# A change to a kernel

A Trainium2 kernel in Tile for eight cores. Each change is traced through the code before it is run; then its result is given, and at the end why.

## The inputs

From the reference program:

~~~python
D_MODEL = 1024
BATCH = 1
SEQ = 512
DEPTH = 2
HEAD_DIM = 128
N_MEM_TOK = 256
MEM_HEADS = 4
MEM_W = MEM_HEADS * HEAD_DIM
A_GROUPS = ((128, 1), (512, 4), (2048, 16))
N_A_GROUPS = len(A_GROUPS)
A_HEADS = 8
A_W = A_HEADS * HEAD_DIM
B_Q_HEADS = 8
B_KV_HEADS = 2
B_GROUP = B_Q_HEADS // B_KV_HEADS
B_W = B_Q_HEADS * HEAD_DIM
B_KV_W = B_KV_HEADS * HEAD_DIM
MIX_W = A_W
BRANCH_W = MIX_W + MEM_W
IN_A = 3 * N_A_GROUPS * A_W + MEM_W + BRANCH_W
IN_B = B_W + 2 * B_KV_W + MEM_W + BRANCH_W
ROPE_THETA = 500000.0
ROT_DIM_A = HEAD_DIM // 4
AXIAL_THETA = 10000.0
GRID_W = 64
Q_BLOCK = 128
EPS = 1e-6
N_A = (DEPTH + 1) // 2
N_B = DEPTH // 2
kernel_name = 'hybrid_dilated_axial_gqa_encoder'
_drawn_inputs = setup_float32
def setup_float32(seed: int = 0) -> dict:
    key = jax.random.key(0)
    ks = jax.random.split(key, 16)
    nrm = jax.random.normal
    f32 = jnp.float32
    return {
        'x': nrm(ks[0], (BATCH, SEQ, D_MODEL), f32),
        'mem': nrm(ks[1], (BATCH, N_MEM_TOK, D_MODEL), f32),
        'norm_g': 1.0 + 0.01 * nrm(ks[2], (DEPTH, D_MODEL), f32),
        'mem_norm_g': 1.0 + 0.01 * nrm(ks[3], (DEPTH, D_MODEL), f32),
        'w_mem_kv': nrm(ks[4], (DEPTH, D_MODEL, 2 * MEM_W), f32) * D_MODEL ** -0.5,
        'mem_qn_g': 1.0 + 0.01 * nrm(ks[5], (DEPTH, HEAD_DIM), f32),
        'mem_kn_g': 1.0 + 0.01 * nrm(ks[6], (DEPTH, HEAD_DIM), f32),
        'w_out': nrm(ks[7], (DEPTH, BRANCH_W, D_MODEL), f32) * BRANCH_W ** -0.5,
        'w_in_a': nrm(ks[8], (N_A, D_MODEL, IN_A), f32) * D_MODEL ** -0.5,
        'qn_a': 1.0 + 0.01 * nrm(ks[9], (N_A, N_A_GROUPS, HEAD_DIM), f32),
        'kn_a': 1.0 + 0.01 * nrm(ks[10], (N_A, N_A_GROUPS, HEAD_DIM), f32),
        'w_in_b': nrm(ks[11], (N_B, D_MODEL, IN_B), f32) * D_MODEL ** -0.5,
        'qn_b': 1.0 + 0.01 * nrm(ks[12], (N_B, HEAD_DIM), f32),
        'kn_b': 1.0 + 0.01 * nrm(ks[13], (N_B, HEAD_DIM), f32),
    }
def setup_float32(seed=0):
    import zlib
    import numpy as np
    out = dict(_drawn_inputs(seed))
    spreads = {}
    factors = {'norm_g': 8.0,
     'mem_norm_g': 8.0,
     'mem_qn_g': 8.0,
     'mem_kn_g': 8.0,
     'qn_a': 8.0,
     'kn_a': 8.0,
     'qn_b': 8.0,
     'kn_b': 8.0}
    for name, (base, spread) in spreads.items():
        noise = np.random.default_rng([zlib.crc32(name.encode()), seed]).standard_normal(out[name].shape)
        drawn = base * np.exp(spread * noise) if base else spread * noise
        out[name] = __import__('jax').numpy.asarray(drawn.astype(out[name].dtype))
    for name, factor in factors.items():
        out[name] = (out[name] * factor).astype(out[name].dtype)
    return out
def setup_inputs():
    return {k: jnp.asarray(v).astype(jnp.bfloat16) for k, v in setup_float32(0).items()}
~~~

## The kernel

This version passes the check below.

~~~python
import numpy as np
import concourse.bass as bass
from concourse import mybir
BF = mybir.dt.bfloat16
F32 = mybir.dt.float32
FR = mybir.dt.float32r
FH = mybir.dt.float16
AF = mybir.ActivationFunctionType
ALU = mybir.AluOpType
AX = mybir.AxisListType
RG = [list(range(8))]
EPS = 1e-6
NEG = -1e30
QS = 128.0 ** -0.5
def input_shard_spec():
    return {}
def _bf16(a):
    import ml_dtypes
    return np.ascontiguousarray(np.asarray(a, np.float32).astype(ml_dtypes.bfloat16))
def _angles(pos, dim, theta):
    inv = theta ** (-np.arange(0, dim, 2, dtype=np.float32) / np.float32(dim))
    return pos.astype(np.float32)[:, None] * inv[None, :].astype(np.float32)
def _tables():
    S = 512
    pos = np.arange(S)
    ang = _angles(pos, 32, 500000.0)
    c, s = np.cos(ang), np.sin(ang)
    ca = np.concatenate([c, c], 1).reshape(4, 128, 32).transpose(1, 0, 2)
    sa = np.concatenate([-s, s], 1).reshape(4, 128, 32).transpose(1, 0, 2)
    ropeA = np.stack([ca, sa], 1).reshape(128, 2 * 4 * 32)
    row = pos // 64
    col = pos % 64
    ab = np.concatenate([_angles(row, 64, 10000.0), _angles(col, 64, 10000.0)], 1)
    c, s = np.cos(ab), np.sin(ab)
    ropeB = np.concatenate([c, c, -s, s], 1)
    p = np.arange(128)
    eye = np.eye(128)
    k = np.arange(516)
    m1 = np.where(np.abs(4 * p[:, None] + 3 - k[None]) <= 64, 0, NEG)
    m2 = np.where(np.abs(p[:, None] - p[None]) <= 64, 0, NEG)
    m3 = np.where((p[:, None] - p[None]) % 4 == 0, 0, NEG)
    qq = np.arange(256)
    rel = qq[None] - p[:, None]
    mt = np.where((rel >= 0) & (rel <= 128), 0, NEG)
    gmul = np.zeros((128, 12))
    gadd = np.zeros((128, 12))
    hi = (p >= 32).astype(np.float32)
    for g in range(3):
        gmul[:, g] = hi * QS
        gadd[:, g] = (1 - hi) * QS
        gmul[:, 3 + g] = hi
        gadd[:, 3 + g] = 1 - hi
    gmul[:, 6:8] = QS
    gmul[:, 8:10] = 1.0
    f32 = np.concatenate([ropeA, gmul, gadd], 1).astype(np.float32)
    bf = _bf16(np.concatenate([eye, np.ones((128, 128)), m2, m3, mt, m1], 1))
    return f32, bf, ropeB.astype(np.float32)
def kernel(tc, ins, outs):
    nc = tc.nc
    PE, ACT, DVE, POOL, SP = nc.tensor, nc.scalar, nc.vector, nc.gpsimd, nc.sync
    x, mem, out = ins["x"], ins["mem"], outs[0]
    f32, bfc, ropeB = _tables()
    c32d = nc.inline_tensor(f32, name="c_f32")
    cbfd = nc.inline_tensor(bfc, name="c_bf")
    rbd = nc.inline_tensor(ropeB, name="c_ropeb")
    with tc.sbuf_pool(name="sb", bufs=1) as sb, tc.psum_pool(name="ps", bufs=1) as pp, tc.manual_schedule():
        def psum(tag, bufs, dt=F32, w=512):
            return pp.tile([128, w], dt, name=tag, tag=tag, bufs=bufs)
        onesh = sb.tile([128, 128], FH, name="onesh")
        zh = sb.tile([128, 512], FH, name="zh")
        DVE.memset(zh[:], 0.0)
        DVE.memset(onesh[:], 1.0)
        spin_ = psum("o", 1)
        def spin(n, w=512, t=None):
            t = spin_ if t is None else t
            for _ in range(n):
                PE.matmul(t[:, 0:w], onesh[:], zh[:, 0:w], start=True, stop=True, skip_group_check=True)
        spin(8)
        ACT.preload_act_table_set("natural_log_exp_and_others")
        pid_s = SP.partition_id()
        pid_g = POOL.partition_id()
        xt = sb.tile([128, 4, 1024], BF, name="xt", tag="xt")
        cbf = sb.tile([128, 768], BF, name="cbf")
        gv1 = sb.tile([16, 128], BF, name="gv1")
        gva = sb.tile([6, 128], BF, name="gva")
        gvb = sb.tile([22, 128], BF, name="gvb")
        c32 = sb.tile([128, 280], F32, name="c32")
        cbfm = sb.tile([128, 516], BF, name="cbfm")
        memt = sb.tile([128, 2, 1024], BF, name="memt")
        rb = sb.tile([128, 256], F32, name="rb")
        xo = sb.tile([128, 512], BF, name="xo")
        ACT.dma_start(out=cbf[:, 0:256], in_=cbfd[:, 0:256])
        ACT.dma_start(out=gv1[:], in_=ins["norm_g"].rearrange("l (j p) -> (l j) p", p=128))
        POOL.dma_start(out=gva[0:3, :], in_=ins["qn_a"][0])
        POOL.dma_start(out=gva[3:6, :], in_=ins["kn_a"][0])
        ident = cbf[:, 0:128]
        ones = cbf[:, 128:256]
        mk2, mk3, mkt = cbf[:, 256:384], cbf[:, 384:512], cbf[:, 512:768]
        mk1 = lambda d: cbfm[:, 3 - d:515 - d]
        ropeA = c32[:, 0:256]
        gmul, gadd = c32[:, 256:268], c32[:, 268:280]
        wa = ins["w_in_a"][0].rearrange("(j p) c -> p j c", p=128)
        wk0 = ins["w_mem_kv"][0].rearrange("(j p) c -> p j c", p=128)
        wk1 = ins["w_mem_kv"][1].rearrange("(j p) c -> p j c", p=128)
        wbd = ins["w_in_b"][0].rearrange("(h j p) c -> p h j c", h=2, p=128)
        def load_pair(src3, c0, c1):
            st_ = sb.tile([128, 2, 8, 128], BF, name="stg", tag="stg", bufs=3)
            SP.dma_start(out=st_[:, 0], in_=src3[:, :, bass.ds(c0, 128)])
            SP.dma_start(out=st_[:, 1], in_=src3[:, :, bass.ds(c1, 128)])
            return st_
        def cast(dst, st_, engs=(POOL, POOL)):
            for u in range(2):
                (engs[u].copy if engs[u] is ACT else engs[u].tensor_copy)(dst[:, :, u * 128:u * 128 + 128], st_[:, u])
        def load_wb(name, lo, hi, **kw):
            t = sb.tile([128, 2, 4, hi - lo], BF, name=name, **kw)
            for h in range(2):
                SP.dma_start(out=t[:, h], in_=wbd[:, h, :, lo:hi])
            return t
        wqk_ = sb.tile([128, 3, 8, 256], FR, name="wqk", tag="big")
        wqk = [wqk_[:, g] for g in range(3)]
        wv_ = sb.tile([128, 3, 8, 256], FR, name="wv3", tag="big2")
        wvg, wv23 = wv_[:, 0], wv_[:, 1]
        wmm = sb.tile([128, 8, 256], FR, name="wmm")
        wkv1 = sb.tile([128, 2, 8, 128], BF, name="wkv1")
        hm = (pid_s // 2) * 128
        own = pid_s * 128
        SP.dma_start(out=xt[:, 0, :], in_=x[0, 0:128, :])
        st0 = load_pair(wa, own, own + 3072)
        SP.dma_start(out=xt[:, 1, :], in_=x[0, 128:256, :])
        SP.dma_start(out=c32[:], in_=c32d[:, :])
        for i in range(2, 4):
            SP.dma_start(out=xt[:, i, :], in_=x[0, i * 128:(i + 1) * 128, :])
        st1 = load_pair(wa, own + 1024, own + 4096)
        for r0, r1, ap in ((0, 16, ins["mem_norm_g"].rearrange("l (j p) -> (l j) p", p=128)),
                           (16, 18, ins["mem_qn_g"][:, :]), (18, 20, ins["mem_kn_g"][:, :]),
                           (20, 21, ins["qn_b"][:, :]), (21, 22, ins["kn_b"][:, :])):
            POOL.dma_start(out=gvb[r0:r1, :], in_=ap)
        kvg16 = sb.tile([128, 8, 256], FH, name="kvg16")
        yg = sb.tile([128, 8, 64], FH, name="yg")
        ymg = sb.tile([128, 8, 64], FH, name="ymg")
        KT = sb.tile([128, 2, 8, 64], FH, name="KT")
        VB = sb.tile([128, 4, 256], FH, name="VB")
        col = tc.collective(replica_groups=RG, shared_outs=[kvg16[:], yg[:], ymg[:], KT[:], VB[:]], sems=4)
        cc = col.__enter__()
        sem_kv, sem_ym, sem_y, sem_b = cc.sems
        ones32 = sb.tile([128, 2], F32, name="ones32")
        POOL.memset(ones32[:], 1.0)
        idh = sb.tile([128, 128], FH, name="idh")
        id32 = sb.tile([128, 128], F32, name="id32")
        pair_ = sb.tile([128, 2, 64], F32, name="pair")
        ident32 = id32[:]
        ng32 = sb.tile([128, 2, 8], F32, name="ng32")
        mg32 = sb.tile([128, 2, 8], F32, name="mg32")
        gg = sb.tile([128, 12], F32, name="gg")
        gbr = sb.tile([128, 448], F32, name="gbr")
        TA = sb.tile([128, 4, 3, 2, 32], F32, name="TA", tag="TA")
        TB = sb.tile([128, 4, 3, 2, 32], F32, name="TB", tag="TB")
        DVE.tensor_copy(id32[:], ident)
        DVE.tensor_copy(idh[:], ident)
        gt1 = psum("tr", 2, BF, 1024)
        PE.transpose(gt1[:, 0:16], gv1[:], ident[0:16, 0:16])
        DVE.tensor_copy(ng32[:].rearrange("p a b -> p (a b)"), gt1[:, 0:16])
        junk = sb.tile([128, 1024], BF, name="junk")
        ss = sb.tile([128, 8], F32, name="ss")
        rr = sb.tile([128, 8], F32, name="rr")
        er = sb.tile([128, 8], F32, name="er")
        lnr = sb.tile([128, 8], F32, name="lnr")
        xgT = sb.tile([128, 8, 512], FR, name="xgT", tag="x16")
        def stats(lo, hi):
            DVE.tensor_scalar(ss[:, lo:hi], ss[:, lo:hi], 1.0 / 1024, EPS, op0=ALU.mult, op1=ALU.add)
            ACT.activation(lnr[:, lo:hi], ss[:, lo:hi], AF.Ln)
            ACT.activation(rr[:, lo:hi], lnr[:, lo:hi], AF.Exp, scale=-0.5)
            DVE.tensor_scalar(er[:, lo:hi], ss[:, lo:hi], EPS, None, op0=ALU.mult)
        def xtile(i):
            for jh in range(2):
                t = psum("tr", 2, BF, 1024)
                for j in range(4):
                    c = (jh * 4 + j) * 128
                    PE.transpose(t[:, j * 128:(j + 1) * 128], xt[:, i, c:c + 128], ident)
                DVE.tensor_tensor(xgT[:, jh * 4:jh * 4 + 4, i * 128:(i + 1) * 128],
                                  t[:, 0:512].rearrange("p (a b) -> p a b", a=4),
                                  ng32[:, 0, jh * 4:jh * 4 + 4].unsqueeze(2).broadcast_to([128, 4, 128]), op=ALU.mult)
        def xsq(i):
            ACT.activation(junk[:], xt[:, i, :], AF.Square, accum_out=ss[:, i:i + 1])
        qT = [sb.tile([128, 512], FR, name=f"qT{g}", tag=f"qT{g}") for g in range(3)]
        kT = [sb.tile([128, 512], FR, name=f"kT{g}", tag=f"kT{g}") for g in range(3)]
        def rstd(dst, src, eps_ap, sc=1.0 / 128):
            DVE.scalar_tensor_tensor(dst, src, sc, eps_ap, op0=ALU.mult, op1=ALU.add)
            ACT.activation(dst, dst, AF.Ln)
            ACT.activation(dst, dst, AF.Exp, scale=-0.5)
        def qk_half(g, tp, t, ps):
            i = tp * 2 + t
            for j in range(8):
                PE.matmul(ps[:, t * 256:t * 256 + 256], xgT[:, j, i * 128:(i + 1) * 128], wqk[g][:, j, :],
                          start=(j == 0), stop=(j == 7))
        def qk_mm(g, tp):
            ps = psum("pj", 3)
            for t in range(2):
                qk_half(g, tp, t, ps)
            return ps
        def qk_sq(ps):
            sq = sb.tile([128, 4], F32, name="sq", tag="sq", bufs=2)
            for u in range(4):
                ACT.activation(junk[:, 0:128], ps[:, u * 128:u * 128 + 128], AF.Square, accum_out=sq[:, u:u + 1])
            return sq
        def qk_rstd(tp, sq):
            rq = sb.tile([128, 4], F32, name="rq", tag="rq", bufs=2)
            rstd(rq[:].rearrange("p (a b) -> p a b", a=2), sq[:].rearrange("p (a b) -> p a b", a=2),
                 er[:, tp * 2:tp * 2 + 2].unsqueeze(2).broadcast_to([128, 2, 2]))
            return rq
        def qk_rope(g, tp, ps, rq):
            qk = sb.tile([128, 2, 2, 128], F32, name="qk", tag="qk", bufs=3)
            DVE.tensor_tensor(qk[:].rearrange("p a b c -> p (a b) c"), ps[:].rearrange("p (a c) -> p a c", a=4),
                              rq[:].unsqueeze(2).broadcast_to([128, 4, 128]), op=ALU.mult)
            r1 = sb.tile([128, 2, 2, 32], F32, name="r1", tag="r1", bufs=2)
            r2 = sb.tile([128, 2, 2, 32], F32, name="r2", tag="r2", bufs=2)
            DVE.tensor_tensor(r1[:], qk[:, :, :, 0:32], TA[:, tp * 2:tp * 2 + 2, g], op=ALU.mult)
            for hf in range(2):
                DVE.tensor_tensor(r2[:, :, :, 16 * hf:16 * hf + 16], qk[:, :, :, 16 - 16 * hf:32 - 16 * hf],
                                  TB[:, tp * 2:tp * 2 + 2, g, :, 16 * hf:16 * hf + 16], op=ALU.mult)
            DVE.tensor_tensor(qk[:, :, :, 0:32], r1[:], r2[:], op=ALU.add)
            return qk
        def qk_tr(g, tp, qk):
            tq = psum("tr", 2)
            for u in range(2):
                for t in range(2):
                    PE.transpose(tq[:, u * 256 + t * 128:u * 256 + t * 128 + 128], qk[:, t, u, :], ident32)
            return tq
        def qk_out(g, tp, tq):
            DVE.tensor_scalar(kT[g][:, tp * 256:tp * 256 + 256], tq[:, 256:512], gg[:, 3 + g:4 + g], None, op0=ALU.mult)
            ACT.activation(qT[g][:, tp * 256:tp * 256 + 256], tq[:, 0:256], AF.Copy, scale=gg[:, g:g + 1])
        cA = ropeA.rearrange("p (s t e) -> p s t e", s=2, t=4)
        g6 = gbr[:, 0:192].rearrange("p (a e) -> p a e", a=6)
        TAv, TBv = TA[:].rearrange("p t g q e -> p t (g q) e"), TB[:].rearrange("p t g q e -> p t (g q) e")
        def tables(lo, hi):
            n = hi - lo
            DVE.tensor_tensor(TAv[:, :, lo:hi], cA[:, 0].unsqueeze(2).broadcast_to([128, 4, n, 32]), g6[:, lo:hi].unsqueeze(1).broadcast_to([128, 4, n, 32]), op=ALU.mult)
            for hf in range(2):
                DVE.tensor_tensor(TBv[:, :, lo:hi, 16 * hf:16 * hf + 16], cA[:, 1, :, 16 * hf:16 * hf + 16].unsqueeze(2).broadcast_to([128, 4, n, 16]),
                                  g6[:, lo:hi, 16 - 16 * hf:32 - 16 * hf].unsqueeze(1).broadcast_to([128, 4, n, 16]), op=ALU.mult)
        xtile(0)
        xsq(0)
        spin(4)
        POOL.tensor_copy(wqk[0][:, :, 0:128], st0[:, 0])
        ACT.copy(wqk[0][:, 0:4, 128:256], st0[:, 1, 0:4])
        DVE.tensor_copy(wqk[0][:, 4:6, 128:256], st0[:, 1, 4:6])
        POOL.tensor_copy(wqk[0][:, 6:8, 128:256], st0[:, 1, 6:8])
        xtile(1)
        xsq(1)
        ps00 = psum("pj", 3)
        qk_half(0, 0, 0, ps00)
        xtile(2)
        xsq(2)
        qk_half(0, 0, 1, ps00)
        gt = psum("tr", 2, BF, 1024)
        PE.transpose(gt[:, 0:6], gva[:], ident[0:6, 0:6])
        bp = psum("tr", 2)
        for r in range(3):
            for qk in range(2):
                PE.matmul(bp[:, (r * 2 + qk) * 32:(r * 2 + qk) * 32 + 32], ident[0:6, qk * 3 + r:1 + qk * 3 + r].broadcast_to([6, 128]), gva[:, 0:32], start=True, stop=True)
        DVE.tensor_tensor(gg[:, 0:6], gt[:, 0:6], gmul[:, 0:6], op=ALU.mult)
        DVE.tensor_tensor(gg[:, 0:6], gg[:, 0:6], gadd[:, 0:6], op=ALU.add)
        DVE.tensor_copy(gbr[:, 0:192], bp[:, 0:192])
        xsq(3)
        stats(0, 4)
        xtile(3)
        st2 = load_pair(wa, own + 2048, own + 5120)
        cast(wqk[1], st1)
        ACT.dma_start(out=cbf[:, 256:768], in_=cbfd[:, 256:768])
        ACT.dma_start(out=cbfm[:], in_=cbfd[:, 768:1284])
        stv1 = load_pair(wa, own + 6144, own + 9728)
        sq = qk_sq(ps00)
        rq = qk_rstd(0, sq)
        tables(0, 2)
        q00 = qk_rope(0, 0, ps00, rq)
        ps = qk_mm(0, 1)
        sq = qk_sq(ps)
        tables(2, 6)
        rq = qk_rstd(1, sq)
        q01 = qk_rope(0, 1, ps, rq)
        cast(wqk[2], st2)
        stv2 = load_pair(wa, own + 7168, own + 8192)
        for i in range(2):
            hh = pid_s % 2 if i == 0 else 1 - pid_s % 2
            SP.dma_start(out=memt[:, i, :], in_=mem[0, bass.ds(hh * 128, 128), :])
        def step(g, tp, old):
            ps = qk_mm(g, tp)
            tq = qk_tr(*old)
            sq = qk_sq(ps)
            rq = qk_rstd(tp, sq)
            qk_out(old[0], old[1], tq)
            return qk_rope(g, tp, ps, rq)
        q10 = step(1, 0, (0, 0, q00))
        cast(wvg, stv1)
        dsel = sb.tile([128, 4, 128], F32, name="dsel", tag="dsel")
        POOL.tensor_tensor(dsel[:], ident32.unsqueeze(1).broadcast_to([128, 4, 128]),
                           rr[:, 0:4].unsqueeze(2).broadcast_to([128, 4, 128]), op=ALU.mult)
        half = pid_g % 2
        xm = sb.tile([128, 8, 256], FR, name="xm", tag="xt")
        rm = sb.tile([128, 2], F32, name="rm")
        em = sb.tile([128, 2], F32, name="em")
        q11 = step(1, 1, (0, 1, q01))
        stk0 = load_pair(wk0, hm, hm + 512)
        POOL.tensor_copy(xm[:], xgT[:, :, bass.ds(half * 256, 256)])
        POOL.tensor_copy(rm[:], rr[:, bass.ds(half * 2, 2)])
        POOL.tensor_copy(em[:], er[:, bass.ds(half * 2, 2)])
        cast(wv23, stv2)
        SP.dma_start(out=wkv1[:, 0], in_=wk1[:, :, bass.ds(hm, 128)])
        SP.dma_start(out=wkv1[:, 1], in_=wk1[:, :, bass.ds(hm + 512, 128)])
        rres = sb.tile([128, 4], F32, name="rres")
        q20 = step(2, 0, (1, 0, q10))
        rp = psum("tr", 2)
        for d in range(4):
            for i in range(4):
                PE.matmul(rp[32 * i:32 * i + 32, d:d + 1], dsel[:, i, d::4], ones32[:, 0:1],
                          start=True, stop=True, skip_group_check=True, tile_position=(0, 32 * i))
        DVE.tensor_copy(rres[:], rp[:, 0:4])
        stmm = load_pair(wa, hm + 9216, hm + 10752)
        q21 = step(2, 1, (1, 1, q11))
        wbkv = load_wb("wbkv", 1024, 1536)
        vg = sb.tile([128, 4, 256], FH, name="vg", tag="v1")
        v23 = sb.tile([128, 4, 256], FH, name="v23")
        def v_half(i, ps, u):
            o_ = (i % 2) * 256
            for j in range(8):
                lt = xgT[:, j, i::4] if u else xgT[:, j, i * 128:(i + 1) * 128]
                PE.matmul(ps[:, o_:o_ + 256], lt, (wv23 if u else wvg)[:, j, :], start=(j == 0), stop=(j == 7))
        def va_evac(i, ps, eng):
            if eng is ACT:
                for t in range(2):
                    ACT.activation(vg[:, i + t, :], ps[:, t * 256:t * 256 + 256], AF.Copy, scale=rr[:, i + t:i + t + 1])
            else:
                DVE.tensor_tensor(vg[:, i:i + 2, :], ps[:].rearrange("p (a b) -> p a b", a=2),
                                  rr[:, i:i + 2].unsqueeze(2).broadcast_to([128, 2, 256]), op=ALU.mult)
        def vb_evac(i, ps):
            o_ = (i % 2) * 256
            ACT.activation(v23[:, i, :], ps[:, o_:o_ + 256], AF.Copy, scale=rres[:, i:i + 1])
        def sig_a(g_ap, tmp_tag, shape):
            e = sb.tile(shape, F32, name="sgm_" + tmp_tag, tag={"a": "sga", "m": "sgm"}[tmp_tag])
            DVE.tensor_scalar(e[:], g_ap, -1.0, 40.0, op0=ALU.mult, op1=ALU.min)
            return e
        def sig_b(e):
            ACT.activation(e[:], e[:], AF.Exp)
            ACT.activation(e[:], e[:], AF.Ln, bias=1.0)
            ACT.activation(e[:], e[:], AF.Exp, scale=-1.0)
        nM = sb.tile([128, 4], F32, name="nM")
        nM2 = sb.tile([128, 4, 2], F32, name="nM2")
        D = sb.tile([128, 128, 4], BF, name="D", tag="D")
        def smax(d):
            S1 = psum("S", 2)
            PE.matmul(S1[:], ident, mk1(d), start=True, stop=False)
            PE.matmul(S1[:], qT[0][:, d::4], kT[0][:], start=False, stop=True)
            DVE.tensor_reduce(nM2[:, d, 0:1], S1[:], axis=AX.X, op=ALU.max)
            S2 = psum("S", 2)
            PE.matmul(S2[:, 0:256], ident, cbf[:, 256:512], start=True, stop=False, skip_group_check=True)
            for g in (1, 2):
                PE.matmul(S2[:, (g - 1) * 128:g * 128], qT[g][:, d::4], kT[g][:, d::4], start=False, stop=True, skip_group_check=True)
            DVE.tensor_reduce(nM2[:, d, 1:2], S2[:, 0:256], axis=AX.X, op=ALU.max)
            DVE.tensor_reduce(nM[:, d:d + 1], nM2[:, d, :], axis=AX.X, op=ALU.max, negate=True)
            DVE.tensor_scalar(D[:, :, d], ident, nM[:, d:d + 1], None, op0=ALU.mult)
        gsT = sb.tile([128, 512], FH, name="gsT", tag="gsT")
        gs = sb.tile([128, 4, 128], FH, name="gs", tag="gs")
        mT0 = sb.tile([128, 8, 256], FR, name="mT0", tag="mT")
        mT1 = sb.tile([128, 8, 128], FH, name="mT1")
        k0 = sb.tile([128, 256], FR, name="k0")
        v0 = sb.tile([128, 2, 128], FH, name="v0")
        kv16 = sb.tile([128, 2, 128], FH, name="kv16")
        mraw = sb.tile([128, 2, 8, 128], BF, name="mraw", tag="PT")
        def mem_tr(i):
            for jh in range(2):
                t = psum("tr", 2, BF, 1024)
                for j in range(4):
                    c = (jh * 4 + j) * 128
                    PE.transpose(t[:, j * 128:(j + 1) * 128], memt[:, i, c:c + 128], ident)
                ACT.copy(mraw[:, i, jh * 4:jh * 4 + 4, :], t[:, 0:512].rearrange("p (a b) -> p a b", a=4))
        def mem_gain(i):
            for l in ((1, 0) if i == 0 else (0,)):
                d_ = mT1[:] if l else mT0[:, :, i * 128:i * 128 + 128]
                POOL.tensor_tensor(d_, mraw[:, i], mg32[:, l, :].unsqueeze(2).broadcast_to([128, 8, 128]), op=ALU.mult)
        def mkv_mm(l, i, ps):
            for j in range(8):
                if l:
                    for u in range(2):
                        PE.matmul(ps[:, u * 128:u * 128 + 128], mT1[:, j, :], wkv1[:, u, j, :], start=(j == 0 and u == 0), stop=(j == 7), skip_group_check=True)
                else:
                    PE.matmul(ps[:, 0:256], mT0[:, j, i * 128:i * 128 + 128], wv_[:, 2, j, :], start=(j == 0), stop=(j == 7))
        def mkv_evac(l, i, ps):
            sq = sb.tile([128, 4], F32, name="sq", tag="sq", bufs=2)
            ACT.activation(junk[:, 0:128], ps[:, 0:128], AF.Square, accum_out=sq[:, 0:1])
            rq = sb.tile([128, 4], F32, name="rq", tag="rq", bufs=2)
            rstd(rq[:, 0:1], sq[:, 0:1], er[:, 4 + i:5 + i])
            km = sb.tile([128, 128], F32, name="km", tag="km", bufs=2)
            DVE.tensor_scalar(km[:], ps[:, 0:128], rq[:, 0:1], None, op0=ALU.mult)
            ACT.activation(kv16[:, 1, :] if l else v0[:, i, :], ps[:, 128:256], AF.Copy, scale=rr[:, 4 + i:5 + i])
            return km
        def mkv_tr(l, i, km):
            tq = psum("tr", 2)
            PE.transpose(tq[:, 0:128], km[:], ident32)
            DVE.tensor_scalar(kv16[:, 0, :] if l else k0[:, i * 128:i * 128 + 128], tq[:, 0:128], gg[:, 8 + l:9 + l], None, op0=ALU.mult)
        pa = psum("pj", 3)
        v_half(0, pa, 0)
        v_half(1, pa, 0)
        gt = psum("tr", 2, BF, 1024)
        PE.transpose(gt[:, 0:22], gvb[:], ident[0:22, 0:22])
        tq = qk_tr(2, 0, q20)
        cast(wv_[:, 2], stk0)
        va_evac(0, pa, ACT)
        DVE.tensor_copy(mg32[:].rearrange("p a b -> p (a b)"), gt[:, 0:16])
        DVE.tensor_tensor(gg[:, 6:12], gt[:, 16:22], gmul[:, 6:12], op=ALU.mult)
        qk_out(2, 0, tq)
        mem_tr(0)
        mem_gain(0)
        pa = psum("pj", 3)
        v_half(2, pa, 0)
        v_half(3, pa, 0)
        tq = qk_tr(2, 1, q21)
        qk_out(2, 1, tq)
        mem_tr(1)
        cast(wmm, stmm)
        mem_gain(1)
        va_evac(2, pa, DVE)
        bp = psum("tr", 2)
        for qk in range(2):
            PE.matmul(bp[:, qk * 128:128 + qk * 128], ident[0:22, 20 + qk:21 + qk].broadcast_to([22, 128]), gvb[:], start=True, stop=True)
        smax(0)
        ACT.copy(gbr[:, 192:448], bp[:, 0:256])
        ACT.activation(junk[:], memt[:, 0, :], AF.Square, accum_out=ss[:, 4:5])
        pb = psum("pj", 3)
        v_half(0, pb, 1)
        smax(1)
        ACT.activation(junk[:], memt[:, 1, :], AF.Square, accum_out=ss[:, 5:6])
        v_half(1, pb, 1)
        vb_evac(0, pb)
        vb_evac(1, pb)
        ea = sig_a(vg[:, :, 128:256], "a", [128, 4, 128])
        sig_b(ea)
        smax(2)
        pb = psum("pj", 3)
        v_half(2, pb, 1)
        smax(3)
        v_half(3, pb, 1)
        stats(4, 6)
        DVE.tensor_tensor(gs[:], ea[:], vg[:, :, 128:256], op=ALU.mult)
        vb_evac(2, pb)
        vb_evac(3, pb)
        pq = psum("pj", 3)
        for t in range(2):
            for j in range(8):
                PE.matmul(pq[:, t * 256:t * 256 + 256], xm[:, j, t * 128:(t + 1) * 128], wmm[:, j, :], start=(j == 0), stop=(j == 7))
        Df = D[:].rearrange("p l d -> p (l d)")
        wo0 = sb.tile([128, 12, 1024], BF, name="wo0", tag="big")
        SP.dma_start(out=wo0[:], in_=ins["w_out"][0].rearrange("(j p) c -> p j c", p=128))
        for h in range(2):
            SP.dma_start(out=rb[64 * h:64 * h + 64, :], in_=rbd[bass.ds(pid_s * 64, 64), :])
            SP.dma_start(out=xo[64 * h:64 * h + 64, :], in_=x[0, bass.ds(pid_s * 64, 64), 512 * h:512 * h + 512])
        wbq = load_wb("wbq", 0, 1024, tag="x16")
        gsm = sb.tile([128, 2, 128], FH, name="gsm")
        gsmT = sb.tile([128, 256], FH, name="gsmT")
        qmT = sb.tile([128, 256], FR, name="qmT")
        PT = sb.tile([128, 4, 512], FH, name="PT", tag="PT")
        oT = spin_
        dn = psum("pj", 3)
        def st_mm(i):
            st = psum("pj", 3)
            lo = 64 if i == 0 else 0
            hi = 192 if i == 3 else 256
            q0 = 128 * i - 64
            PE.matmul(st[:, lo:hi], ident, mkt[:, lo:hi], start=True, stop=False, skip_group_check=True)
            PE.matmul(st[:, lo:hi], ones, Df[:, q0 + lo:q0 + hi], start=False, stop=False, skip_group_check=True)
            PE.matmul(st[:, lo:hi], kT[0][:, i * 128:(i + 1) * 128], qT[0][:, q0 + lo:q0 + hi], start=False, stop=True, skip_group_check=True)
            PE.matmul(st[:, 256:512], ident, cbf[:, 256:512], start=True, stop=False, skip_group_check=True)
            for g in (1, 2):
                o_ = 256 + (g - 1) * 128
                PE.matmul(st[:, o_:o_ + 128], ones, Df[:, i::4], start=False, stop=False, skip_group_check=True)
                PE.matmul(st[:, o_:o_ + 128], kT[g][:, i::4], qT[g][:, i::4], start=False, stop=True, skip_group_check=True)
            ACT.activation(PT[:, i, lo:512 if hi == 256 else hi], st[:, lo:512 if hi == 256 else hi], AF.Exp)
            if hi != 256:
                ACT.activation(PT[:, i, 256:512], st[:, 256:512], AF.Exp)
        def pv_mm(i):
            lo = 64 if i == 0 else 0
            hi = 192 if i == 3 else 256
            q0 = 128 * i - 64
            for dst, a1, a2, a3 in ((dn, onesh[:], onesh[:], onesh[:]), (oT, vg[:, i, 0:128], v23[:, i, 0:128], v23[:, i, 128:256])):
                PE.matmul(dst[:, q0 + lo:q0 + hi], a1, PT[:, i, lo:hi], start=(i == 0), stop=False, skip_group_check=True)
                PE.matmul(dst[:, i::4], a2, PT[:, i, 256:384], start=False, stop=False, skip_group_check=True)
                PE.matmul(dst[:, i::4], a3, PT[:, i, 384:512], start=False, stop=(i == 3), skip_group_check=True)
        pm0 = psum("S", 2)
        mkv_mm(0, 0, pm0)
        psv = pq[:].rearrange("p (t u e) -> p t u e", t=2, u=2)
        sq = sb.tile([128, 4], F32, name="sq", tag="sq", bufs=2)
        for t in range(2):
            ACT.activation(junk[:, 0:128], psv[:, t, 0, :], AF.Square, accum_out=sq[:, t:t + 1])
        rq = sb.tile([128, 4], F32, name="rq", tag="rq", bufs=2)
        rstd(rq[:, 0:2], sq[:, 0:2], em[:])
        qm = sb.tile([128, 2, 128], F32, name="qm", tag="qm")
        DVE.tensor_tensor(qm[:], psv[:, :, 0, :], rq[:, 0:2].unsqueeze(2).broadcast_to([128, 2, 128]), op=ALU.mult)
        grm = sb.tile([128, 2, 128], F32, name="grm", tag="grm")
        DVE.tensor_tensor(grm[:], psv[:, :, 1, :], rm[:].unsqueeze(2).broadcast_to([128, 2, 128]), op=ALU.mult)
        pm2 = psum("S", 2)
        mkv_mm(0, 1, pm2)
        km0 = mkv_evac(0, 0, pm0)
        st_mm(0)
        tq = psum("tr", 2)
        for t in range(2):
            PE.transpose(tq[:, t * 128:t * 128 + 128], qm[:, t, :], ident32)
        DVE.tensor_scalar(qmT[:], tq[:, 0:256], gg[:, 6:7], None, op0=ALU.mult)
        mkv_tr(0, 0, km0)
        km0b = mkv_evac(0, 1, pm2)
        em_ = sig_a(grm[:], "m", [128, 2, 128])
        sig_b(em_)
        st_mm(1)
        mkv_tr(0, 1, km0b)
        S = psum("S", 2)
        for t in range(2):
            PE.matmul(S[:, t * 256:t * 256 + 256], qmT[:, t * 128:(t + 1) * 128], k0[:], start=True, stop=True)
        nMm = sb.tile([128, 2], F32, name="nMm")
        DVE.tensor_reduce(nMm[:], S[:, 0:512].rearrange("p (t k) -> p t k", t=2), axis=AX.X, op=ALU.max, negate=True)
        Dm = sb.tile([128, 2, 128], BF, name="Dm", tag="Dm")
        DVE.tensor_tensor(Dm[:], ident.unsqueeze(1).broadcast_to([128, 2, 128]), nMm[:].unsqueeze(2).broadcast_to([128, 2, 128]), op=ALU.mult)
        Dmf = Dm[:].rearrange("p t q -> p (t q)")
        pv_mm(0)
        wbm = load_wb("wbm", 1536, 2048, tag="mT")
        wbg = sb.tile([128, 2, 4, 1536], BF, name="wbg", tag="big2")
        SP.dma_start(out=wbg[:, 0], in_=wbd[:, 0, :, 2048:3584])
        TAB = sb.tile([128, 2, 2, 128], F32, name="TAB", tag="sga")
        for qk in range(2):
            g_ = gbr[:, 192 + qk * 128:320 + qk * 128]
            POOL.tensor_tensor(TAB[:, 0, qk], rb[:, 0:128], g_, op=ALU.mult)
            for hf in range(2):
                POOL.tensor_tensor(TAB[:, 1, qk, 64 * hf:64 * hf + 64], rb[:, 128 + 64 * hf:192 + 64 * hf], g_[:, 64 - 64 * hf:128 - 64 * hf], op=ALU.mult)
        POOL.tensor_scalar(TAB[:, :, 0], TAB[:, :, 0], QS, None, op0=ALU.mult)
        st_mm(2)
        PTm = sb.tile([128, 512], FH, name="PTm", tag="PTm")
        stm = psum("S", 2)
        for s_ in range(2):
            PE.matmul(stm[:, s_ * 256:s_ * 256 + 256], ones, Dmf, start=True, stop=False)
            PE.matmul(stm[:, s_ * 256:s_ * 256 + 256], k0[:, s_ * 128:(s_ + 1) * 128], qmT[:], start=False, stop=True)
        ACT.activation(PTm[:], stm[:, 0:512], AF.Exp)
        DVE.tensor_tensor(gsm[:], em_[:], grm[:], op=ALU.mult)
        tg = psum("tr", 2, FH, 1024)
        for i in range(4):
            PE.transpose(tg[:, i * 128:(i + 1) * 128], gs[:, i, :], idh[:])
        DVE.tensor_copy(gsT[:], tg[:, 0:512])
        pv_mm(1)
        st_mm(3)
        om = psum("S", 2)
        for s_ in range(2):
            PE.matmul(om[:, 256:512], onesh[:], PTm[:, s_ * 256:s_ * 256 + 256], start=(s_ == 0), stop=(s_ == 1))
        for s_ in range(2):
            PE.matmul(om[:, 0:256], v0[:, s_, :], PTm[:, s_ * 256:s_ * 256 + 256], start=(s_ == 0), stop=(s_ == 1))
        pv_mm(2)
        tg = psum("tr", 2, FH, 1024)
        for t in range(2):
            PE.transpose(tg[:, t * 128:(t + 1) * 128], gsm[:, t, :], idh[:])
        DVE.tensor_copy(gsmT[:], tg[:, 0:256])
        ytm = sb.tile([128, 256], F32, name="ytm", tag="qm")
        rdm = sb.tile([128, 256], F32, name="rdm", tag="grm")
        ym = sb.tile([128, 8, 64], FH, name="ym")
        ACT.activation(rdm[:], om[:, 256:512], AF.Ln)
        ACT.activation(rdm[:], rdm[:], AF.Exp, scale=-1.0)
        DVE.tensor_tensor(ytm[:], om[:, 0:256], gsmT[:], op=ALU.mult)
        for k in range(2):
            POOL.tensor_tensor(ym[:, k * 4:k * 4 + 4, :], ytm[:].rearrange("p (s t) -> p s t", s=4), rdm[:].rearrange("p (s t) -> p s t", s=4), op=ALU.mult)
        n_ym = cc.remote_dma_broadcast_einops(ymg[:], ym[:], remote_sem=sem_ym, rearrange="R p S f -> S p R f")
        pv_mm(3)
        y = sb.tile([128, 512], FH, name="y")
        yt = sb.tile([128, 512], F32, name="yt", tag="dsel")
        rd = sb.tile([128, 512], F32, name="rd", tag="gr")
        ACT.activation(rd[:], dn[:], AF.Ln)
        ACT.activation(rd[:], rd[:], AF.Exp, scale=-1.0)
        DVE.tensor_tensor(yt[:], oT[:], gsT[:], op=ALU.mult)
        DVE.tensor_tensor(y[:], yt[:], rd[:], op=ALU.mult)
        n_y = cc.remote_dma_broadcast_einops(yg[:], y[:].rearrange("p (s t) -> p s t", s=8), remote_sem=sem_y, rearrange="R p S f -> S p R f")
        pm1 = psum("S", 2)
        mkv_mm(1, 0, pm1)
        sspin = psum("S", 2)
        spin(4, t=sspin)
        km1 = mkv_evac(1, 0, pm1)
        ACT.dma_start(out=wbg[:, 1], in_=wbd[:, 1, :, 2048:3584])
        spin(6, t=sspin)
        mkv_tr(1, 0, km1)
        cc.wait_inc(sem_ym, n_ym, acquire=[ymg[:]])
        yms = sb.tile([128, 4, 64], FH, name="yms")
        POOL.tensor_copy(yms[:].unsqueeze(2), ymg[:].rearrange("p (m h) t -> p m h t", h=2)[:, :, bass.ds(pid_g // 4, 1), :])
        n_kv = cc.remote_dma_broadcast_einops(kvg16[:], kv16[:].rearrange("p a b -> p (a b)"), remote_sem=sem_kv, repeat="R p f -> S p R f")
        cc.wait_inc(sem_y, n_y, acquire=[yg[:]])
        DVE.tensor_tensor(pair_[:], ident[:, 0:64].unsqueeze(1).broadcast_to([128, 2, 64]), ident[:, 64:128].unsqueeze(1).broadcast_to([128, 2, 64]), op=ALU.add)
        pair = pair_[:].rearrange("p a b -> p (a b)")
        def outproj(acc, ylist, w):
            for n_, k in enumerate([8, 9, 10, 11, 0, 1, 2, 3, 4, 5, 6, 7]):
                for h in range(2):
                    PE.matmul(acc[64 * h:64 * h + 64, :], ylist[k], w[:, k, 512 * h:512 * h + 512],
                              start=(n_ == 0), stop=(n_ == 11), skip_group_check=True)
        acc = psum("pj", 3)
        outproj(acc, [yms[:, k, :] for k in range(0)] + [yg[:, k, :] for k in range(8)] + [yms[:, k, :] for k in range(4)], wo0)
        x1 = sb.tile([128, 512], F32, name="x1")
        x1h = sb.tile([128, 512], FH, name="x1h", tag="gs")
        DVE.tensor_tensor(x1h[:], acc[:], xo[:], op=ALU.add)
        s1 = sb.tile([128, 1], F32, name="s1")
        spin(4, 256)
        th = psum("tr", 2, FH, 1024)
        for jj in range(4):
            PE.transpose(th[:, jj * 128:(jj + 1) * 128], x1h[:, jj * 128:(jj + 1) * 128], idh[:])
        ACT.activation(junk[:, 0:512], x1h[:], AF.Square, accum_out=s1[:])
        hT = sb.tile([128, 2, 4, 64], FH, name="hT")
        DVE.tensor_tensor(hT[:], th[:, 0:512].rearrange("p (j h t) -> p h j t", j=4, h=2),
                          ng32[:, 1, :].rearrange("p (h j) -> p h j", h=2).unsqueeze(3).broadcast_to([128, 2, 4, 64]), op=ALU.mult)
        spin(4, 256)
        tp_ = psum("tr", 2)
        PE.matmul(tp_[:, 0:1], pair, s1[:], start=True, stop=True)
        rs = sb.tile([128, 1], F32, name="rs")
        er1 = sb.tile([128, 1], F32, name="er1")
        DVE.tensor_scalar(rs[:], tp_[:, 0:1], 1.0 / 1024, EPS, op0=ALU.mult, op1=ALU.add)
        DVE.tensor_scalar(er1[:], rs[:], EPS, None, op0=ALU.mult)
        ACT.activation(rs[:], rs[:], AF.Ln)
        ACT.activation(rs[:], rs[:], AF.Exp, scale=-0.5)
        dg = sb.tile([64, 64], FH, name="dg")
        DVE.tensor_scalar(dg[:], ident[0:64, 0:64], rs[0:64, :], None, op0=ALU.mult)
        DVE.tensor_tensor(x1[:], acc[:], xo[:], op=ALU.add)
        def proj2(acc_ap, w, c0, c1, n):
            for k in range(8):
                for hh, c in ((0, c0), (1, c1)):
                    PE.matmul(acc_ap[64 * hh:64 * hh + 64, 0:n], hT[:, k // 4, k % 4, :], w[:, k // 4, k % 4, c:c + n],
                              start=(k == 0), stop=(k == 7), skip_group_check=True)
        def normrope(dst, src, n, p0, qk, rope):
            s = slice(p0, 128)
            sqb = sb.tile([128, 4], F32, name="sq", tag="sq", bufs=2)
            for u in range(n):
                ACT.activation(junk[s, 0:128], src[s, u * 128:u * 128 + 128], AF.Square, accum_out=sqb[s, u:u + 1])
            rqb = sb.tile([128, 4], F32, name="rq", tag="rq", bufs=2)
            def factor():
                DVE.scalar_tensor_tensor(sqb[s, 0:n], sqb[s, 0:n], 1.0 / 128, er1[s, :].broadcast_to([128 - p0, n]), op0=ALU.mult, op1=ALU.add)
                ACT.activation(rqb[s, 0:n], sqb[s, 0:n], AF.Ln)
                ACT.activation(rqb[s, 0:n], rqb[s, 0:n], AF.Exp, scale=-0.5)
            sv = src[s, 0:n * 128].rearrange("p (a c) -> p a c", a=n)
            bc = rqb[s, 0:n].unsqueeze(2).broadcast_to([128 - p0, n, 128])
            if not rope:
                factor()
                DVE.tensor_tensor(dst[s], sv, bc, op=ALU.mult)
                return
            ta = sb.tile([128, 4, 128], F32, name="tab", tag="qT1")
            tb = sb.tile([128, 4, 128], F32, name="tbb", tag="qT2")
            factor()
            DVE.tensor_tensor(ta[s, 0:n], sv, TAB[s, 0, qk].unsqueeze(1).broadcast_to([128 - p0, n, 128]), op=ALU.mult)
            for hf in range(2):
                DVE.tensor_tensor(tb[s, 0:n, 64 * hf:64 * hf + 64], sv[:, :, 64 - 64 * hf:128 - 64 * hf],
                                  TAB[s, 1, qk, 64 * hf:64 * hf + 64].unsqueeze(1).broadcast_to([128 - p0, n, 64]), op=ALU.mult)
            DVE.tensor_tensor(ta[s, 0:n], ta[s, 0:n], tb[s, 0:n], op=ALU.add)
            DVE.tensor_tensor(dst[s], ta[s, 0:n], bc, op=ALU.mult)
        kvp = psum("pj", 3)
        proj2(kvp, wbkv, 256, 0, 256)
        rsb = psum("tr", 2)
        PE.matmul(rsb[:, 0:64], onesh[0:64, :], dg[:], start=True, stop=True)
        vb = sb.tile([64, 256], FH, name="vb")
        kb = sb.tile([128, 2, 128], FH, name="kb")
        qp = psum("pj", 3)
        proj2(qp, wbq, 0, 512, 512)
        rsc = sb.tile([128, 64], F32, name="rsc")
        hTn = sb.tile([128, 2, 4, 64], FH, name="hTn")
        normrope(kb, kvp, 2, 64, 1, True)
        ACT.copy(rsc[:], rsb[:, 0:64])
        POOL.tensor_tensor(hTn[:].rearrange("p h j t -> p (h j) t"), hT[:].rearrange("p h j t -> p (h j) t"),
                           rsc[:].unsqueeze(1).broadcast_to([128, 8, 64]), op=ALU.mult)
        ACT.activation(vb[:], kvp[0:64, 0:256], AF.Copy, scale=rs[0:64, :])
        n_b = cc.remote_dma_broadcast_einops(VB[:], vb[:], remote_sem=sem_b, repeat="R (p j) f -> S (R p) j f", sizes={"p": 16, "j": 4})
        tk = psum("tr", 2, FH, 1024)
        for h in range(2):
            PE.transpose(tk[:, h * 64:h * 64 + 64], kb[64:128, h, :], idh[64:128, 64:128])
        kbT = sb.tile([128, 128], FH, name="kbT")
        DVE.tensor_copy(kbT[:], tk[:, 0:128])
        mp = psum("pj", 3)
        proj2(mp, wbm, 0, 256, 256)
        n_b += cc.remote_dma_broadcast_einops(KT[:], kbT[:].rearrange("p (h t) -> p h t", h=2), remote_sem=sem_b, repeat="R p h t -> S p h R t")
        qb = sb.tile([128, 4, 128], FH, name="qb", tag="v1")
        normrope(qb, qp, 4, 0, 0, True)
        wo1 = sb.tile([128, 12, 1024], BF, name="wo1", tag="big")
        ACT.dma_start(out=wo1[:], in_=ins["w_out"][1].rearrange("(j p) c -> p j c", p=128))
        gp1 = psum("S", 2)
        gp2 = psum("S", 2)
        def gates(b0, b1):
            for b in range(b0, b1):
                for k in range(8):
                    PE.matmul((gp1 if b < 8 else gp2)[:, (b % 8) * 64:(b % 8) * 64 + 64], wbg[:, k // 4, k % 4, b * 128:b * 128 + 128], hTn[:, k // 4, k % 4, :],
                              start=(k == 0), stop=(k == 7), skip_group_check=True)
        gates(0, 6)
        tk = psum("tr", 2, FH, 1024)
        for u in range(4):
            PE.transpose(tk[:, u * 128:u * 128 + 128], qb[:, u, :], idh[:])
        QT = sb.tile([128, 2, 4, 64], FH, name="QT", tag="gsT")
        DVE.tensor_copy(QT[:], tk[:, 0:512].rearrange("p (u h t) -> p h u t", u=4, h=2))
        QTf = QT[:].rearrange("p h u t -> p h (u t)")
        qmb = sb.tile([128, 2, 128], FH, name="qmb")
        eB = sb.tile([128, 768], F32, name="eB", tag="TB")
        cc.wait_inc(sem_b, n_b, acquire=[KT[:], VB[:]])
        cc.wait_inc(sem_kv, n_kv, acquire=[kvg16[:]])
        col.__exit__(None, None, None)
        xa = sb.tile([128, 2, 8, 256], BF, name="xa", tag="xt")
        col = tc.collective(replica_groups=RG, shared_outs=[xa[:]], sems=2)
        cc = col.__enter__()
        sem_x = cc.sems
        nMq = [sb.tile([128, 2], F32, name=f"nMq{h}") for h in range(2)]
        Dq = [sb.tile([128, 2, 128], BF, name=f"Dq{h}", tag=("D", "Dq1")[h]) for h in range(2)]
        k1v = kvg16[:].rearrange("p (m s) (a e) -> p m s a e", s=2, a=2)
        for h in range(2):
            for t in range(2):
                Sq = psum("pj", 3)
                PE.matmul(Sq[:], QT[:, h, t * 2:t * 2 + 2, :].rearrange("p a b -> p (a b)"),
                          KT[:, h].rearrange("p r t -> p (r t)"), start=True, stop=True)
                DVE.tensor_reduce(nMq[h][:, t:t + 1], Sq[:], axis=AX.X, op=ALU.max, negate=True)
                if h + t == 1:
                    gates(6 + 3 * h, 9 + 3 * h)
            if h == 0:
                normrope(qmb, mp, 2, 0, 0, False)
            DVE.tensor_tensor(Dq[h][:], ident.unsqueeze(1).broadcast_to([128, 2, 128]), nMq[h][:].unsqueeze(2).broadcast_to([128, 2, 128]), op=ALU.mult)
        tk = psum("tr", 2, FH, 1024)
        for u in range(2):
            PE.transpose(tk[:, u * 128:u * 128 + 128], qmb[:, u, :], idh[:])
        QmT = sb.tile([128, 2, 2, 64], FH, name="QmT")
        ACT.activation(QmT[:], tk[:, 0:256].rearrange("p (u h t) -> p h u t", u=2, h=2), AF.Copy, scale=gg[:, 7:8])
        DVE.tensor_scalar(eB[:, 0:512], gp1[:], -1.0, 40.0, op0=ALU.mult, op1=ALU.min)
        DVE.tensor_scalar(eB[:, 512:768], gp2[:, 0:256], -1.0, 40.0, op0=ALU.mult, op1=ALU.min)
        Sm = [psum("tr", 2) for _ in range(2)]
        nMb = sb.tile([128, 2], F32, name="nMb")
        Db = sb.tile([128, 2, 128], BF, name="Db", tag="Dm")
        gsB = sb.tile([128, 768], FH, name="gsB")
        PB = [sb.tile([128, 4, 256], FH, name=f"PB{h}", tag=f"kT{h}") for h in range(2)]
        PTb = sb.tile([128, 512], FH, name="PTb", tag="PTm")
        def stb(h, jp):
            st = psum("pj", 3)
            PE.matmul(st[:].rearrange("p (a b) -> p a b", a=2), ones, Dq[h][:].rearrange("p t q -> p (t q)").unsqueeze(1).broadcast_to([128, 2, 256]),
                      start=True, stop=False, skip_group_check=True)
            for a in range(2):
                PE.matmul(st[:, a * 256:a * 256 + 256], KT[:, h].rearrange("p r t -> p (r t)")[:, jp * 2 + a::4], QTf[:, h, :], start=False, stop=True, skip_group_check=True)
            ACT.activation(PB[h][:, jp * 2:jp * 2 + 2, :].rearrange("p a b -> p (a b)"), st[:], AF.Exp)
        def pvb(h, j):
            PE.matmul(ob[h][:, 256:512], onesh[:], PB[h][:, j, :], start=(j == 0), stop=(j == 3), skip_group_check=True)
            PE.matmul(ob[h][:, 0:256], VB[:, j, h * 128:h * 128 + 128], PB[h][:, j, :], start=False, stop=(j == 3), skip_group_check=True)
        yBh = [sb.tile([128, 4, 64], FH, name=f"yB{h}", tag=f"yB{h}") for h in range(3)]
        yt2 = [sb.tile([128, 256], F32, name=f"yt2{h}", tag=("dsel", "gr")[h]) for h in range(2)]
        rd2 = [sb.tile([128, 256], F32, name=f"rd2{h}", tag=("kT2", "qT0")[h]) for h in range(2)]
        def ychain(h):
            ACT.activation(rd2[h][:], ob[h][:, 256:512], AF.Ln)
            ACT.activation(rd2[h][:], rd2[h][:], AF.Exp, scale=-1.0)
            DVE.tensor_tensor(yt2[h][:], ob[h][:, 0:256], gsB[:, h * 256:h * 256 + 256], op=ALU.mult)
            DVE.tensor_tensor(yBh[h][:].rearrange("p a b -> p (a b)"), yt2[h][:], rd2[h][:], op=ALU.mult)
        stb(0, 0)
        stb(0, 1)
        for m in range(4):
            PE.matmul(Sm[m // 2][(m % 2) * 64:(m % 2) * 64 + 64, 0:256].rearrange("p (s e) -> p s e", s=2),
                      QmT[:, m // 2, m % 2, :], k1v[:, m, :, 0, :], start=True, stop=True, skip_group_check=True)
        for t in range(2):
            DVE.tensor_reduce(nMb[:, t:t + 1], Sm[t][:, 0:256], axis=AX.X, op=ALU.max, negate=True)
        DVE.tensor_tensor(Db[:], ident.unsqueeze(1).broadcast_to([128, 2, 128]), nMb[:].unsqueeze(2).broadcast_to([128, 2, 128]), op=ALU.mult)
        Dbf = Db[:].rearrange("p t q -> p (t q)")
        ob = [psum("o", 1), psum("pj", 3)]
        ACT.activation(eB[:], eB[:], AF.Exp)
        stb(1, 0)
        pvb(0, 0)
        pvb(0, 1)
        stm = [psum("tr", 2) for _ in range(2)]
        for s_ in range(2):
            PE.matmul(stm[s_][:, 0:256], ones, Dbf, start=True, stop=False, skip_group_check=True)
            for m in range(4):
                o_ = m * 64
                PE.matmul(stm[s_][:, o_:o_ + 64], k1v[:, m, s_, 0, :], QmT[:, m // 2, m % 2, :], start=False, stop=True, skip_group_check=True)
        pvb(0, 2)
        pvb(0, 3)
        stb(1, 1)
        ACT.activation(eB[:], eB[:], AF.Ln, bias=1.0)
        ACT.activation(eB[:], eB[:], AF.Exp, scale=-1.0)
        DVE.tensor_tensor(gsB[:, 0:512], eB[:, 0:512], gp1[:], op=ALU.mult)
        DVE.tensor_tensor(gsB[:, 512:768], eB[:, 512:768], gp2[:, 0:256], op=ALU.mult)
        for s_ in range(2):
            ACT.activation(PTb[:, s_ * 256:s_ * 256 + 256], stm[s_][:, 0:256], AF.Exp)
        ychain(0)
        for j in range(4):
            pvb(1, j)
        om, omd = psum("tr", 2), psum("tr", 2)
        for s_ in range(2):
            PE.matmul(omd[:, 0:256], onesh[:], PTb[:, s_ * 256:s_ * 256 + 256], start=(s_ == 0), stop=(s_ == 1))
        for m in range(4):
            for s_ in range(2):
                PE.matmul(om[:, m * 64:m * 64 + 64], k1v[:, m, s_, 1, :], PTb[:, s_ * 256 + m * 64:s_ * 256 + m * 64 + 64], start=(s_ == 0), stop=(s_ == 1))
        ytb = sb.tile([128, 256], F32, name="ytb", tag="qm")
        rdb = sb.tile([128, 256], F32, name="rdb", tag="grm")
        ychain(1)
        ACT.activation(rdb[:], omd[:, 0:256], AF.Ln)
        ACT.activation(rdb[:], rdb[:], AF.Exp, scale=-1.0)
        DVE.tensor_tensor(ytb[:], om[:, 0:256], gsB[:, 512:768], op=ALU.mult)
        DVE.tensor_tensor(yBh[2][:].rearrange("p a b -> p (a b)"), ytb[:], rdb[:], op=ALU.mult)
        x2 = sb.tile([128, 2, 256], BF, name="x2")
        ov = out[0].rearrange("(r t) (h u f) -> t h u r f", r=8, h=2, u=2)
        ns = []
        accs = [psum("pj", 3) for _ in range(2)]
        def outb(u, ks):
            for k in ks:
                for h in range(2):
                    PE.matmul(accs[u][64 * h:64 * h + 64, 0:256], yBh[k // 4][:, k % 4, :], wo1[:, k, 512 * h + 256 * u:512 * h + 256 * u + 256],
                              start=(k == 0), stop=(k == 11), skip_group_check=True)
        spin(5, t=psum("S", 2))
        for u in range(2):
            outb(u, range(4))
        outb(0, range(4, 8))
        for u in range(2):
            outb(u, range(8 - 4 * u, 12))
            acc = accs[u]
            DVE.tensor_tensor(x2[:, u], acc[:, 0:256], x1[:, 256 * u:256 * u + 256], op=ALU.add)
            ns.append(cc.remote_dma_broadcast_einops(xa[:, u], x2[:, u], remote_sem=sem_x[u], repeat="R p f -> S p R f"))
        for u in range(2):
            cc.wait_inc(sem_x[u], ns[u], acquire=[xa[:, u]])
            SP.dma_start(out=ov[:, 0, u], in_=xa[0:64, u])
            ACT.dma_start(out=ov[:, 1, u], in_=xa[64:128, u])
        col.__exit__(None, None, None)
~~~

## The check

Each version is built for the chip and then run in the instruction-level simulator with its race detector on. The run must end, and the outputs must be finite and agree with the reference within bounds. A version can fail by a data race, a semaphore race, a deadlock, NaN or inf, wrong values, a read of memory that it has not written, or a refusal by the build. The simulator fills memory that was never written with NaN and refuses most reads of bytes that still belong to an earlier tile. Tile gives a tile its slot at its first write; tiles of one tag take their slots in the order in which the code first writes them, while other ready work may be reordered; a deadlock over slots is found when the kernel is built. The race detector takes semaphore waits and drains, with what follows from them, as order. Queue order serves between TensorE's matmuls and transposes, except in the row-tile case below; on another engine it does not order a compute instruction's write after an earlier compute instruction's read, whatever the distance. It also counts as data races, when nothing orders them, two engines on one PSUM bank and 32-partition quadrant, reads included; two matmuls from different row tiles of one tiling mode into one bank and quadrant; and two Pool instructions in which different Q7 cores both read or both write the same 16 partitions, the cores being counted from each operand's start partition. A wait on an engine's compute instruction covers its earlier compute instructions. Most reads of SBUF or PSUM bytes last written under another tensor's name are refused, padding included.

## Change 1, to the kernel above

~~~diff
--- before.py
+++ after.py
@@ -1,6 +1,8 @@
 import numpy as np
 import concourse.bass as bass
 from concourse import mybir
+from concourse.libnrt import PhysicalAddress
+from concourse.replica_groups import get_dma_mask_from_physical, logical_to_physical_core_id
 BF = mybir.dt.bfloat16
 F32 = mybir.dt.float32
 FR = mybir.dt.float32r
@@ -694,8 +696,8 @@
         cc.wait_inc(sem_b, n_b, acquire=[KT[:], VB[:]])
         cc.wait_inc(sem_kv, n_kv, acquire=[kvg16[:]])
         col.__exit__(None, None, None)
-        xa = sb.tile([128, 2, 8, 256], BF, name="xa", tag="xt")
-        col = tc.collective(replica_groups=RG, shared_outs=[xa[:]], sems=2)
+        xa = [sb.tile([128, 8, 256], BF, name=f"xa{u}", tag=("xt", "PT")[u]) for u in range(2)]
+        col = tc.collective(replica_groups=RG, shared_outs=[xa[0][:], xa[1][:]], sems=2)
         cc = col.__enter__()
         sem_x = cc.sems
         nMq = [sb.tile([128, 2], F32, name=f"nMq{h}") for h in range(2)]
@@ -788,7 +790,7 @@
         ACT.activation(rdb[:], rdb[:], AF.Exp, scale=-1.0)
         DVE.tensor_tensor(ytb[:], om[:, 0:256], gsB[:, 512:768], op=ALU.mult)
         DVE.tensor_tensor(yBh[2][:].rearrange("p a b -> p (a b)"), ytb[:], rdb[:], op=ALU.mult)
-        x2 = sb.tile([128, 2, 256], BF, name="x2")
+        x2 = [sb.tile([128, 256], BF, name=f"x2{u}") for u in range(2)]
         ov = out[0].rearrange("(r t) (h u f) -> t h u r f", r=8, h=2, u=2)
         ns = []
         accs = [psum("pj", 3) for _ in range(2)]
@@ -797,6 +799,15 @@
                 for h in range(2):
                     PE.matmul(accs[u][64 * h:64 * h + 64, 0:256], yBh[k // 4][:, k % 4, :], wo1[:, k, 512 * h + 256 * u:512 * h + 256 * u + 256],
                               start=(k == 0), stop=(k == 11), skip_group_check=True)
+        def send_to_first(u):
+            for arm in tc.SwitchCoreId([mybir.EngineType.Pool]):
+                node, rank = arm.pa.node_id, arm.logical % 8
+                phys = [logical_to_physical_core_id(arm.logical - rank + r, node) for r in range(8)]
+                to = PhysicalAddress.from_phys(phys[0], node)
+                cc.remote_dma(xa[u][:, rank, :], x2[u][:], remote_sem=sem_x[u], pid=to.pnc, routing_id=to.rid,
+                              dma_engine_mask=get_dma_mask_from_physical(arm.pa.phys, phys[0]))
+                if rank == 0:
+                    cc.wait_inc(sem_x[u], sum(get_dma_mask_from_physical(q, phys[0]).bit_count() for q in phys), acquire=[xa[u][:]])
         spin(5, t=psum("S", 2))
         for u in range(2):
             outb(u, range(4))
@@ -804,10 +815,9 @@
         for u in range(2):
             outb(u, range(8 - 4 * u, 12))
             acc = accs[u]
-            DVE.tensor_tensor(x2[:, u], acc[:, 0:256], x1[:, 256 * u:256 * u + 256], op=ALU.add)
-            ns.append(cc.remote_dma_broadcast_einops(xa[:, u], x2[:, u], remote_sem=sem_x[u], repeat="R p f -> S p R f"))
+            DVE.tensor_tensor(x2[u][:], acc[:, 0:256], x1[:, 256 * u:256 * u + 256], op=ALU.add)
+            send_to_first(u)
         for u in range(2):
-            cc.wait_inc(sem_x[u], ns[u], acquire=[xa[:, u]])
-            SP.dma_start(out=ov[:, 0, u], in_=xa[0:64, u])
-            ACT.dma_start(out=ov[:, 1, u], in_=xa[64:128, u])
+            SP.dma_start(out=ov[:, 0, u], in_=xa[u][0:64])
+            ACT.dma_start(out=ov[:, 1, u], in_=xa[u][64:128])
         col.__exit__(None, None, None)
~~~

### Trace

**Step 1. The hunks.**
- Imports: `PhysicalAddress`, `get_dma_mask_from_physical`, `logical_to_physical_core_id`. No memory.
- `xa` becomes two `[128, 8, 256]` BF tiles, `xa0` on tag `xt` and `xa1` on tag `PT`; `shared_outs` lists both; two semaphores as before.
- `x2` becomes two `[128, 256]` BF tiles, untagged.
- `send_to_first(u)` is new: a Pool switch over core ids, one `remote_dma` per core into `xa[u][:, rank, :]` of `phys[0]`, and a `wait_inc` on `sem_x[u]` only where `rank == 0`.
- The send loop: the broadcast, which stored into all eight cores, becomes `send_to_first(u)`.
- The final loop: `cc.wait_inc(sem_x[u], ns[u], acquire=[xa[:, u]])` is removed; the two output DMAs per `u` remain, outside any branch.

**Step 2. Space and slots.** One `xa[u]` takes 8·256·2 = 4096 bytes per partition. Tag `xt` is sized by `xt` (4·1024·2 = 8192) and `xm` (8·256·4 = 8192), so it does not grow. Tag `PT` holds `mraw` (2·8·128·2 = 4096) and `PT` (4·512·2 = 4096), so `xa1` fits exactly. The two `x2` tiles are 512 bytes each, 1024 together as before. No build refusal for space arises.

**Step 3. Does a remote store land on live `PT` or `xm`?** The last readers of `PT` are the matmuls of `pv_mm(3)`, well before the second collective is opened; the last readers of `xm` are the `pq` matmuls. On the receiving core, `n_y` is sent only after `oT` and `dn` have been evacuated, which needs `pv_mm(3)`. The later `cc.wait_inc(sem_y, ...)` and `sem_b` waits on every core need the contributions of core 0, so core 0 has passed those reads before any other core reaches its second-layer projection. `PB0` and `PB1` use tags `kT0` and `kT1`, not `PT`, and `PTb` uses `PTm`. The slot is quiet by the time a remote store can arrive.

**Step 4. Shapes of the new operands.** Source `x2[u][:]` is `[128, 256]`; destination `xa[u][:, rank, :]` is `[128, 256]` at byte offset rank·512, so rank 0 is at 0, rank 3 at 1536 and rank 7 at 3584, ending at 4096. Both are SBUF and BF. `ov[:, 0, u]` has shape (t, r, f) = `[64, 8, 256]`, which matches `xa[u][0:64]`; `xa[u][64:128]` matches `ov[:, 1, u]`. The layout agrees with the old `xa[:, u]`.

**Step 5. `x2` producer.** `DVE.tensor_tensor(x2[u][:], acc[:, 0:256], x1[...])` writes each tile before `send_to_first(u)` reads it, under the same name. Separate tiles for the two values of `u` remove any sharing between the second add and the first send. PSUM is unchanged: `accs` still holds two `pj` slots.

**Step 6. Can core 0 block?** On core 0 Pool sends its own block and then waits for eight contributions to `sem_x[0]`. Ranks 1 to 7 send `u = 0` with no wait on `sem_x[0]`. Only after that does core 0 send `u = 1`, which no other core waits for. Its own TensorE and DVE do not depend on Pool for `outb(1, ...)`: `wo1`, `yBh` and `x1` are ready. There is no printed cycle.

**Step 7. Does the awaited count equal the increments?** The wait takes the sum over `q` of the bit counts of `get_dma_mask_from_physical(q, phys[0])`; every sender uses the mask for its own `arm.pa.phys` and the same target. The two agree if one increment comes per selected engine. The body of `remote_dma` is left out, so this cannot be settled further. `sem_x[0]` and `sem_x[1]` are separate, which fits the Trainium skill's DMA page: one semaphore per transfer in flight, since two sharing one can satisfy a wait early.

**Step 8. Core 0's output DMAs.** The wait carries `acquire=[xa[u][:]]` inside the rank 0 arm, executed on Pool. `SP.dma_start(... in_=xa[u][0:64])` and the ACT one read the acquired tile afterwards, so the dependency is from that acquire. On core 0 the data of all eight ranks is present at the read. How an acquire inside one arm is propagated past the switch is not printed.

**Step 9. Who writes `xa` on cores 1 to 7?** Listing the writers: the only store into `xa` is `cc.remote_dma(xa[u][:, rank, :], ...)`, whose `to` is always built from `phys[0]`. With rank = 1 the block goes to core 0; rank = 4 and rank = 7 likewise. No rank stores into its own `xa` except rank 0. Before the change, `remote_dma_broadcast_einops(xa[:, u], x2[:, u], ..., repeat="R p f -> S p R f")` filled all eight blocks on every core. The removed wait was also executed by every core.

**Step 10. Do cores 1 to 7 read `xa`?** The final loop is
`SP.dma_start(out=ov[:, 0, u], in_=xa[u][0:64])` and
`ACT.dma_start(out=ov[:, 1, u], in_=xa[u][64:128])`.
It stands outside `send_to_first` and its switch, so each of the eight cores runs it for u = 0 and u = 1. On core 1, `xa[0]` occupies the slot of tag `xt`, whose bytes were last written as `xm` by `POOL.tensor_copy(xm[:], ...)`. `xa[1]` occupies the slot of tag `PT`, last written as `PT` by the exponentials of `st_mm`. Even columns that `PT` skipped hold `mraw`. No line writes either slot under the name `xa0` or `xa1` on that core.

**Step 11. Could another line make these bytes valid?** `shared_outs=[xa[0][:], xa[1][:]]` declares destinations; no printed line stores data through it. The acquire that might transfer ownership sits under `if rank == 0`. If ownership did move at the collective's entry, the bytes would still be unwritten for `xa`. If only the output of core 0 is compared with the reference, the stored value on cores 1 to 7 does not matter, yet the source read itself still happens there and is the refused kind. The one escape is a check that does not watch those cores.

**Step 12. Weighing.** Space, shapes, slot reuse, `x2` and the Pool wait close. The open points in steps 7 and 8 rest on helper code that is not printed. The certain fault, on every schedule, is the unconditional output DMA on seven cores whose `xa` receives nothing: it reads bytes still belonging to `xm` and `PT`. The forecast is a refusal of that read, met first at the `u = 0` output DMA on a core other than the first.

Verdict before the run: it reads memory that it has not written, or goes out of bounds (chance of passing: 24 in 100).

### Result

The version read memory that it had not written, or went out of bounds.

~~~text
concourse.bass_interp.WorkerFailure: Worker process crashed during simulation: 2 (exit code 1), 3 (exit code 1), 8 (exit code 1)
Worker 2 raised RuntimeError: Attempt to read data for sbuf tensor xa0_1242 (id: 164) accessed memory that's potentially conflicting with
- xm_402 (line 301, id: 70)
(The other workers' errors are in this exception's `raised`, and on stderr.)
~~~

## Trying a fix

Step 10 found it. Worker 2 reads `xa0_1242` (id 164) over `xm_402` (id 70): tag `xt`, never stored there under `xa0`. Workers 3 and 8 crashed too, their errors not shown. The repair must confine both output DMAs for each `u` to the rank 0 arm.

~~~diff
--- before.py
+++ after.py
@@ -809,4 +809,6 @@
                 if rank == 0:
                     cc.wait_inc(sem_x[u], sum(get_dma_mask_from_physical(q, phys[0]).bit_count() for q in phys), acquire=[xa[u][:]])
+                    POOL.dma_start(out=ov[:, 0, u], in_=xa[u][0:64])
+                    POOL.dma_start(out=ov[:, 1, u], in_=xa[u][64:128])
         spin(5, t=psum("S", 2))
         for u in range(2):
@@ -818,6 +820,3 @@
             DVE.tensor_tensor(x2[u][:], acc[:, 0:256], x1[:, 256 * u:256 * u + 256], op=ALU.add)
             send_to_first(u)
-        for u in range(2):
-            SP.dma_start(out=ov[:, 0, u], in_=xa[u][0:64])
-            ACT.dma_start(out=ov[:, 1, u], in_=xa[u][64:128])
         col.__exit__(None, None, None)
~~~

Only the receiving core now reads `xa`, inside the arm whose acquire makes both reads wait for that arm's count. Pool is already the switch's engine, and no other core's `u = 0` send depends on core 0's later send, so no cycle arises. The risks are the awaited count, which rests on helper code not printed, and a comparison that also looks at the outputs of cores 1 to 7, which nothing writes. The second risk weighs most. Chance of passing: 66 in 100.

The patched version passed the check.

The pass confirms that the refused reads are gone and that the awaited count holds in the simulator; it was not run on a chip. The patch cures the fault. It gives up SP and ACT for the output, and core 0's Pool now waits for all `u = 0` blocks before its `u = 1` send. "must confine" is too strong: storing on all eight cores also fills `xa`, though it undoes the change. Cores 1 to 7 leave `out` unwritten.

## Why change 1 failed

The deciding rule comes from the check's text: most reads of SBUF or PSUM bytes last written under another tensor's name are refused, these DMA reads among them, on whichever core they happen. Before the change, the broadcast filled `xa` on all eight cores, and each core's output reads waited for that count. On a chip the seven cores' reads would likely return the slots' old bytes, harming only those cores' outputs.

The trace in hindsight. The forecast was right, by the right cause. Steps 9 and 10 decided it.

Step 6 is false: "Only after that does core 0 send `u = 1`". `cc.wait_inc` here executes nothing and holds no engine; this core's later accesses of `xa[u]` wait. So in the failing version Pool on core 0 does not wait for the eight contributions between the two sends, and the "Pool wait" that step 12 lists as closed does not exist. Step 8, "executed on Pool", and step 9, "The removed wait was also executed by every core", err alike: it was only declared.

Steps 7 and 8 rested on left-out helper code. Step 8's doubt closes by rule: a read after the join waits for the largest count over the arms, the others being padded. In the patched version the reads are inside the arm and wait for that arm's count. Step 7's count is upheld in the simulator by the patched version's pass. Step 11's escape, a check that does not watch those cores, is ruled out for reads by the refusal, though the pass with their `out` unwritten suggests that their outputs are not compared.

To carry over. When a broadcast is narrowed to fewer receiving cores, list every core that still reads the destination, and find who writes those bytes under that tile's name on each.
